# A change to a kernel

A Trainium2 kernel in raw Bass for eight cores. Each change is traced through the code before it is run; then its result is given, and at the end why.

## The inputs

From the reference program:

~~~python
D_MODEL = 1024
BATCH = 8
SEQ = 2048
DEPTH = 2
MIX_WIDTH = D_MODEL // 2
RET_HEADS = 4
RET_V_DIM = MIX_WIDTH // RET_HEADS
RET_QK_DIM = RET_V_DIM // 2
RET_CHUNK = 128
SC_WIDTH = MIX_WIDTH
SC_KERNEL = 3
CF_WIDTH = MIX_WIDTH
CF_KERNEL = 31
N_BRANCH = 3
D_FF = int(round(8 * D_MODEL / 3 / 256)) * 256
FFN_KERNEL = 3
ROPE_BASE = 10000.0
EPS = 1e-6
IN_SIZES = [RET_HEADS * RET_QK_DIM, RET_HEADS * RET_QK_DIM, MIX_WIDTH, MIX_WIDTH,
            SC_WIDTH, SC_WIDTH, SC_WIDTH, CF_WIDTH, CF_WIDTH, N_BRANCH * D_MODEL]
IN_WIDTH = sum(IN_SIZES)
def setup_inputs(seed: int = 0) -> dict:
    key = jax.random.key(seed)
    ks = jax.random.split(key, 20)
    f32 = jnp.float32
    def w(k, shape, fan_in):
        return jax.random.normal(k, shape, f32) * (fan_in ** -0.5)
    def gain(k, shape):
        return 1.0 + 0.02 * jax.random.normal(k, shape, f32)
    def small(k, shape):
        return 0.01 * jax.random.normal(k, shape, f32)
    L = DEPTH
    return {
        "x": jax.random.normal(ks[0], (BATCH, SEQ, D_MODEL), f32),
        "norm_mix_pre": gain(ks[1], (L, D_MODEL)),
        "norm_mix_post": gain(ks[2], (L, D_MODEL)),
        "norm_ffn_pre": gain(ks[3], (L, D_MODEL)),
        "norm_ffn_post": gain(ks[4], (L, D_MODEL)),
        "w_in": w(ks[5], (L, D_MODEL, IN_WIDTH), D_MODEL),
        "w_ret_out": w(ks[6], (L, MIX_WIDTH, D_MODEL), MIX_WIDTH),
        "sc_conv_w": w(ks[7], (L, SC_KERNEL, SC_WIDTH), SC_KERNEL),
        "w_sc_out": w(ks[8], (L, SC_WIDTH, D_MODEL), SC_WIDTH),
        "cf_conv_w": w(ks[9], (L, CF_KERNEL, CF_WIDTH), CF_KERNEL),
        "cf_conv_b": small(ks[10], (L, CF_WIDTH)),
        "cf_ln_g": gain(ks[11], (L, CF_WIDTH)),
        "cf_ln_b": small(ks[12], (L, CF_WIDTH)),
        "w_cf_out": w(ks[13], (L, CF_WIDTH, D_MODEL), CF_WIDTH),
        "w_o": w(ks[14], (L, D_MODEL, D_MODEL), D_MODEL),
        "w_up": w(ks[15], (L, D_MODEL, 2 * D_FF), D_MODEL),
        "ffn_conv_w": w(ks[16], (L, FFN_KERNEL, 2 * D_FF), FFN_KERNEL),
        "w_down": w(ks[17], (L, D_FF, D_MODEL), D_FF),
    }
~~~

## The kernel

This version passes the check below. Parts that the changes do not touch are left out, as marked.

~~~python
import numpy as np
import concourse.bass as bass
import concourse.mybir as mybir
from concourse.bass_utils import run_bass_kernel_spmd
F32 = mybir.dt.float32
BF16 = mybir.dt.bfloat16
AF = mybir.ActivationFunctionType
ALU = mybir.AluOpType
D = 1024
SEQ = 2048
NL = 2
NFF = 22
# ... lines 13 to 15 left out
PV_MIXPRE, PV_FFNPRE, PV_SCW, PV_CFW, PV_CFB, PV_LNG, PV_LNB, PV_FGW, PV_FVW = 0, 8, 16, 28, 156, 160, 164, 168, 234
NPV = 300
# ... lines 18 to 22 left out
def weight_blocks():
    blocks = [("q", 8, 512), ("k", 8, 512), ("v", 8, 512), ("g", 8, 512)]
    blocks += [("cf%d" % j, 8, 256) for j in range(4)]
# ... lines 26 to 36 left out
def prep_layer_stream(inp, l):
# ... lines 38 to 46 left out
    for j in range(4):
        s = slice(j * 128, (j + 1) * 128)
        parts["sc%d" % j] = np.concatenate([w_in[:, 1536:2048][:, s], w_in[:, 2048:2560][:, s], w_in[:, 2560:3072][:, s]], axis=1)
        parts["cf%d" % j] = np.concatenate([w_in[:, 3072:3584][:, s], w_in[:, 3584:4096][:, s]], axis=1)
# ... lines 51 to 53 left out
    for f in range(8):
        s = slice(f * 128, (f + 1) * 128)
# ... lines 56 to 62 left out
    for j in range(NFF):
        s = slice(j * 128, (j + 1) * 128)
# ... lines 65 to 74 left out
def prep_pv(inp, l):
# ... lines 76 to 85 left out
    pv[:, PV_CFB:PV_CFB + 4] = fm(inp["cf_conv_b"][l], 4)
# ... lines 87 to 116 left out
class Sem:
    def __init__(self, nc, name):
# ... lines 119 to 121 left out
        self.at = {}
    def inc(self, key, by=1):
        self.n += by
        self.at[key] = self.n
        return by
    def note(self, key):
        self.at[key] = self.n
    def count(self, key):
        return self.at.get(key, 0)
class Sketch:
    def wait_ge(self, *a):
        return self
    def then_inc(self, *a):
        return self
# ... lines 136 to 139 left out
class Eng:
# ... lines 141 to 143 left out
    def wait_ge(self, sem, key):
        v = sem.count(key)
        if self.past.get(sem.name, 0) < v:
            self.past[sem.name] = v
            self.e.wait_ge(sem.h, v)
class Banks:
    def __init__(self, first):
        self.first = first
        self.at = {}
        self.reset()
    def reset(self):
        self.g = 0
        self.freed = [self.first] * 8
    def take(self, key, sem, freed_key, n=1):
        if n == 2:
            self.g += self.g % 2
        b = self.g % 8
        self.g += n
        free = self.freed[b:b + n]
        self.freed[b:b + n] = [(sem, freed_key)] * n
        self.at[key] = b
        return b, (free[0] if n == 1 else free)
def build():
    nc = bass.Bass("TRN2", target_bir_lowering=False, dynamic_dma_scratch_size=16384)
    blocks, offs, WCOLS = weight_blocks()
    x_d = nc.dram_tensor("x", [SEQ, D], F32, kind="ExternalInput").ap()
    wst_d = nc.dram_tensor("wst", [NL, 128, WCOLS], F32, kind="ExternalInput").ap()
    pv_d = nc.dram_tensor("pv", [128, NL, NPV], F32, kind="ExternalInput").ap()
    gbc_d = nc.dram_tensor("gbc", [NL, 4, 128, D], F32, kind="ExternalInput").ap()
    cst_d = nc.dram_tensor("cst", [128, NCST], F32, kind="ExternalInput").ap()
# ... lines 174 to 179 left out
    PV = nc.alloc_sbuf_tensor("PVt", [128, NL, NPV], F32)
# ... lines 181 to 183 left out
    ONEC = nc.alloc_sbuf_tensor("ONEC", [128, 128], BF16)
# ... lines 185 to 194 left out
    PS = nc.alloc_psum_tensor("PS", [128, 8, 512], F32)
    ARENA = nc.alloc_sbuf_tensor("arena", [128, 105 * 512], BF16)
    def place(kb, shape, dtype):
        n = int(np.prod(shape))
        o = int(kb * 512)
        a = ARENA[:, o:o + n * (2 if dtype == F32 else 1)]
        if dtype == F32:
            a = a.bitcast(F32)
        if len(shape) == 1:
            return a
        if len(shape) == 2:
            return a.rearrange("p (a b) -> p a b", a=shape[0])
        return a.rearrange("p (a b c) -> p a b c", a=shape[0], b=shape[1])
    ART, AST, ACFT = place(0, [4, 1024], BF16), place(8, [4, 1024], BF16), place(16, [4, 1024], BF16)
    QT, KT, QXT = place(24, [2, 1024], BF16), place(28, [2, 1024], BF16), place(32, [2, 1024], BF16)
    ROPE = [place(66, [2, 512], F32), place(36, [2, 512], F32)]
    T1, T2 = [place(40 + 2 * i, [512], F32) for i in range(2)], [place(44 + 2 * i, [512], F32) for i in range(2)]
    CX, SB = [place(48 + 2 * i, [512], F32) for i in range(2)], [place(48 + 2 * i, [512], F32) for i in range(2)]
    VB, SG = [place(52 + i, [512], BF16) for i in range(2)], [place(54 + i, [512], BF16) for i in range(2)]
    KZ, SMK = [place(56 + i, [256], BF16) for i in range(2)], [place(58 + i, [512], BF16) for i in range(2)]
# ... lines 215 to 221 stand in the diff
    MT = place(24, [8, 1024], BF16)
    SGM = [place(40 + 2 * i, [512], F32) for i in range(3)]
    MM_, TM = [place(46 + 2 * i, [512], F32) for i in range(2)], [place(50 + 2 * i, [512], F32) for i in range(2)]
    WD, ACTT = place(0, [NFF, 1024], BF16), place(44, [NFF, 1024], BF16)
    ACC = [[place(88 + 8 * i + 4 * gv, [1024], F32) for gv in range(2)] for i in range(2)]
    PN = {"f": [place(76 + 4 * i, [1024], F32) for i in range(2)], "m": [place(88 + 4 * i, [1024], F32) for i in range(2)]}
    HN = {"f": [place(84 + 2 * i, [1024], BF16) for i in range(2)], "m": [place(96 + 2 * i, [1024], BF16) for i in range(2)]}
    SQ = {"f": [place(72 + 2 * i, [1024], BF16) for i in range(2)], "m": [place(100 + 2 * i, [1024], BF16) for i in range(2)]}
# ... lines 230 to 237 left out
    for i, (s, name) in enumerate(stream):
        size = 2 * offs[name][1] * offs[name][2]
        if top + size > RING_B:
            top = 0
        lies.append((top, top + size))
        over.append(max([j for j in range(i) if lies[j][0] < top + size and lies[j][1] > top], default=-1))
        top += size
# ... lines 245 to 249 left out
    with nc.cleanup_on_exit():
        cst_in, pv_in, wd_in = Sem(nc, "cst_in"), Sem(nc, "pv_in"), Sem(nc, "wd_in")
        gpost_in, gpre_in = Sem(nc, "gpost_in"), Sem(nc, "gpre_in")
        x_in = [Sem(nc, "x_in%d" % i) for i in range(8)]
# ... lines 254 to 256 left out
        sh_in = [Sem(nc, "sh_in%d" % i) for i in range(4)]
        pre_mm, qk_mm, ret_mm, sc_mm = Sem(nc, "pre_mm"), Sem(nc, "qk_mm"), Sem(nc, "ret_mm"), Sem(nc, "sc_mm")
        cf_mm, ln_mm, mrg_mm, y_mm, up_mm = Sem(nc, "cf_mm"), Sem(nc, "ln_mm"), Sem(nc, "mrg_mm"), Sem(nc, "y_mm"), Sem(nc, "up_mm")
        pre_act, ret_act, sc_act, cf_act = Sem(nc, "pre_act"), Sem(nc, "ret_act"), Sem(nc, "sc_act"), Sem(nc, "cf_act")
# ... lines 261 to 263 left out
        cf_dve, ln_dve, mrg_dve, post_dve = Sem(nc, "cf_dve"), Sem(nc, "ln_dve"), Sem(nc, "mrg_dve"), Sem(nc, "post_dve")
        up_dve = Sem(nc, "up_dve")
        pre_pool, post_pool, ret_pool, up_pool = Sem(nc, "pre_pool"), Sem(nc, "post_pool"), Sem(nc, "ret_pool"), Sem(nc, "up_pool")
        sems = [cst_in, pv_in, wd_in, gpost_in, gpre_in, *x_in, *rope_in, *ring_in, *out_sent, *sh_in,
                pre_mm, qk_mm, ret_mm, sc_mm, cf_mm, ln_mm, mrg_mm, y_mm, up_mm,
                pre_act, ret_act, sc_act, cf_act, ln_act, mrg_act, post_act, up_act,
                cst_dve, pre_dve, qk_dve, ret_dve, sc_dve, cf_dve, ln_dve, mrg_dve, post_dve, up_dve,
                pre_pool, post_pool, ret_pool, up_pool, ln_pool]
        banks = Banks((cst_in, "none"))
        def bank(key):
            return PS[:, banks.at[key], :]
        def pair(key):
            b = banks.at[key]
            return PS[:, b:b + 2, :].rearrange("p a b -> p (a b)")
        def bank_b(key):
            return PS[:, banks.at[key], :].bitcast(BF16)[:, 0:512]
        def bank_w(key):
            return PS[:, banks.at[key], :].bitcast(BF16)
        HS = [0, 2, 1, 3]
        def tensor_prog(pe):
# ... lines 284 to 288 left out
            def transposes(s, sub, t, spare=None):
                k = (s, sub, t)
                if spare is None:
                    b, free = banks.take(("tr",) + k, pre_act, k + ("ht",))
                    pe.wait_ge(*free)
                else:
                    banks.at[("tr",) + k] = spare
# ... lines 296 to 303 left out
            def qk(s):
                for pt in range(2):
                    for which in ("q", "k"):
# ... lines 307 to 309 left out
                        for c in range(2):
                            for half in range(2):
                                key = (s, which, pt, c, half)
                                b, free = banks.take(("qk",) + key, qk_dve, key)
                                pe.wait_ge(*free)
                                for kc in range(8):
                                    t = pe.e.matmul(PS[:, b, :], lhsT=W[:, kc, half * 256 + c * 128:half * 256 + (c + 1) * 128],
# ... lines 317 to 322 left out
            def ret_front(s, i):
                l, hf = s % 2, s // 2
                n = hf * 8 + i
                tok = slice(i * 128, (i + 1) * 128)
# ... lines 327 to 330 left out
                b, free = banks.take(("v",) + k, ret_act, k + ("v",))
                pe.wait_ge(*free)
                for kc in range(8):
                    t = pe.e.matmul(PS[:, b, :], lhsT=HT[:, kc, tok], rhs=Wv[:, kc, :], start=kc == 0, stop=kc == 7)
                t.then_inc(ret_mm.h, ret_mm.inc(k + ("v",)))
                block_ready(s, "g")
                b, free = banks.take(("g",) + k, ret_act, k + ("g",))
                pe.wait_ge(*free)
                for kc in range(8):
                    t = pe.e.matmul(PS[:, b, :], lhsT=HT[:, kc, tok], rhs=Wg[:, kc, :], start=kc == 0, stop=kc == 7)
                t.then_inc(ret_mm.h, ret_mm.inc(k + ("g",)))
                b, free = banks.take(("kt",) + k, ret_dve, k + ("kz",))
                pe.wait_ge(*free)
# ... lines 344 to 347 left out
                for ab in range(2):
                    b, free = banks.take(("s%d" % ab,) + k, ret_dve, k + ("sm%d" % ab,))
                    pe.wait_ge(*free)
                for h in range(4):
                    o = HS[h]
                    rows = slice((h % 2) * 64, (h % 2) * 64 + 64)
                    t = pe.e.matmul(bank(("s%d" % (o // 2),) + k)[:, (o % 2) * 128:(o % 2) * 128 + 128],
                                    lhsT=KT[rows, h // 2, tok], rhs=QT[rows, h // 2, tok], start=True, stop=True)
                t.then_inc(ret_mm.h, ret_mm.inc(k + ("s",)))
            def ret_out(s, i):
                l, hf = s % 2, s // 2
                n = hf * 8 + i
                tok = slice(i * 128, (i + 1) * 128)
                k = (s, i)
                for ab in range(2):
                    b, free = banks.take(("o%d" % ab,) + k, ret_act, k + ("on",))
                    pe.wait_ge(*free)
                pe.wait_ge(ret_act, k + ("v",))
                pe.wait_ge(ret_dve, k + ("sm1",))
                if n > 0:
                    pe.wait_ge(ret_dve, before(s, i) + ("rb",))
                    pe.wait_ge(qk_dve, (s, "qx", i // 4))
                for h in range(4):
                    o = HS[h]
                    rows = slice((h % 2) * 64, (h % 2) * 64 + 64)
                    out = bank(("o%d" % (o // 2),) + k)[:, (o % 2) * 128:(o % 2) * 128 + 128]
                    t = pe.e.matmul(out, lhsT=SMK[i % 2][:, o * 128:(o + 1) * 128], rhs=VB[i % 2][:, h * 128:(h + 1) * 128],
                                    start=True, stop=n == 0)
                    if n > 0:
                        t = pe.e.matmul(out, lhsT=QXT[rows, h // 2, tok], rhs=RB[rows, l, h // 2, :], start=False, stop=True)
                t.then_inc(ret_mm.h, ret_mm.inc(k + ("o",)))
                if n < 15:
                    b, free = banks.take(("kv",) + k, ret_dve, k + ("rs",))
                    pe.wait_ge(*free)
                    pe.wait_ge(ret_dve, k + ("kz",))
                    for p in range(2):
                        t = pe.e.matmul(PS[:, b, p * 256:(p + 1) * 256], lhsT=KZ[i % 2][:, p * 128:(p + 1) * 128],
                                        rhs=VB[i % 2][:, p * 256:(p + 1) * 256], start=True, stop=True)
                    t.then_inc(ret_mm.h, ret_mm.inc(k + ("kv",)))
            def ret_tail(s, i):
                k = (s, i)
                b, free = banks.take(("at",) + k, ret_act, k + ("art",))
                pe.wait_ge(*free)
                pe.wait_ge(ret_dve, k + ("aa",))
                for k4 in range(4):
                    t = pe.e.transpose(out=bank_b(("at",) + k)[:, k4 * 128:(k4 + 1) * 128],
# ... lines 394 to 409 stand in the diff
                for pt in range(2):
                    for c in range(3):
                        key = (s, j, pt, c)
                        b, free = banks.take(("sc",) + key, sc_dve if c == 2 else sc_act, key)
                        pe.wait_ge(*free)
                        for kc in range(8):
                            t = pe.e.matmul(PS[:, b, :], lhsT=W[:, kc, c * 128:(c + 1) * 128],
# ... lines 417 to 419 left out
            def sc_tail(s, j):
                for pt in range(2):
                    key = (s, j, pt, "u")
                    b, free = banks.take(("sc",) + key, sc_dve, key)
                    pe.wait_ge(*free)
                    pe.wait_ge(sc_dve, (s, j, 1, 2))
                    for t3 in range(3):
                        t = pe.e.matmul(PS[:, b, :], lhsT=DGS[j % 2][:, t3, :], rhs=PJ[j % 2][:, pt * 512 + t3:pt * 512 + t3 + 512],
# ... lines 428 to 436 left out
            def cf_front(s, j, pt):
                W = ring(s, "cf%d" % j)
                block_ready(s, "cf%d" % j)
                for c in range(2):
                    key = (s, j, pt, c)
                    b, free = banks.take(("cf",) + key, cf_dve, (s, j, pt))
                    if c == 1:
                        banks.freed[b] = (cf_act, key)
                    pe.wait_ge(*free)
                    for kc in range(8):
                        t = pe.e.matmul(PS[:, b, :], lhsT=W[:, kc, c * 128:(c + 1) * 128],
                                        rhs=HT[:, kc, pt * 512:(pt + 1) * 512], start=kc == 0, stop=kc == 7)
# ... lines 449 to 467 stand in the diff
                    b, free = banks.take(("ln",) + key, ln_act if what == "m" else ln_dve, (s, "msq") if what == "m" else (s, "var"), 2)
                    for f in free:
                        pe.wait_ge(*f)
# ... lines 471 to 477 stand in the diff
                for f in range(8):
                    W = ring(s, "gb%d" % f)
                    Wg = W[:, 0, 0:3072].rearrange("p (k n) -> p k n", n=384)
                    Wb = W[:, 0, 3072:4608].rearrange("p (k n) -> p k n", n=384)
                    block_ready(s, "gb%d" % f)
                    for pt in range(2):
                        sl = slice(pt * 512, (pt + 1) * 512)
                        for br in range(3):
                            key = (s, f, pt, br)
                            b, free = banks.take(("mg",) + key, mrg_act, key)
                            pe.wait_ge(*free)
                            for kc in range(8):
                                t = pe.e.matmul(PS[:, b, :], lhsT=Wg[:, kc, br * 128:(br + 1) * 128], rhs=HT[:, kc, sl],
                                                start=kc == 0, stop=kc == 7)
                            t.then_inc(mrg_mm.h, mrg_mm.inc(key + ("g",)))
                            b, free = banks.take(("my",) + key, mrg_dve, key)
                            pe.wait_ge(*free)
                            if br == 0:
                                pe.wait_ge(ret_act, (s, 7, "art"))
# ... lines 497 to 500 left out
                            for k4 in range(4):
                                t = pe.e.matmul(PS[:, b, :], lhsT=Wb[:, k4, br * 128:(br + 1) * 128], rhs=AB[br][:, k4, sl],
# ... lines 503 to 505 left out
            def wo(s):
                for t in range(8):
                    k = (s, "f", t)
                    pe.wait_ge(mrg_dve, (s, 7, t // 4, 2, "mt"))
                    b, free = banks.take(("y",) + k, post_dve, k + ("t",), 2)
                    for f in free:
                        pe.wait_ge(*f)
                    for h in range(2):
                        Wo = ring(s, "wo%d" % h)
                        block_ready(s, "wo%d" % h)
                        for kc in range(8):
                            y = pe.e.matmul(PS[:, b + h, :], lhsT=MT[:, kc, t * 128:(t + 1) * 128], rhs=Wo[:, kc, :],
# ... lines 518 to 523 left out
            def up(s):
                def take(j):
                    at = []
                    for gv in range(2):
                        b, free = banks.take(("up", s, j, gv), up_dve, (s, j, gv), 2)
                        for f in free:
                            pe.wait_ge(*f)
                        at.append(b)
                    return at
                def half(at, j, gv, pt):
                    W = ring(s, "up%d" % j)
                    for kc in range(8):
                        u = pe.e.matmul(PS[:, at[gv] + pt, :], lhsT=W[:, kc, gv * 128:(gv + 1) * 128],
# ... lines 537 to 541 left out
                at = [take(0), take(1)]
                spare = [at[1][0] + 1, at[1][1] + 1, at[1][0] + 1]
# ... lines 544 to 546 left out
                half(at[0], 0, 0, 0)
                half(at[0], 0, 1, 0)
                transposes(s, "f", late[0], spare[0])
                block_ready(s, "up1")
                half(at[1], 1, 0, 0)
                transposes(s, "f", late[1], spare[1])
                half(at[1], 1, 1, 0)
# ... lines 554 to 556 left out
                for j in range(2):
                    for gv in range(2):
                        half(at[j], j, gv, 1)
                for j in range(2, NFF):
                    block_ready(s, "up%d" % j)
                    at = take(j)
                    for gv in range(2):
                        for pt in range(2):
                            half(at, j, gv, pt)
            def down(s):
                for t in range(8):
                    k = (s + 1, "m", t)
                    b, free = banks.take(("y",) + k, post_dve, k + ("t",), 2)
                    for f in free:
# ... lines 571 to 573 left out
                    for h in range(2):
                        for kc in range(NFF):
                            y = pe.e.matmul(PS[:, b + h, :], lhsT=ACTT[:, kc, t * 128:(t + 1) * 128], rhs=WD[:, kc, h * 512:(h + 1) * 512],
# ... lines 577 to 579 left out
                        transposes(s + 1, "m", t - LAG["f"])
                y_mm.note(("down", s))
            pe.wait_ge(cst_dve, "idb")
            for t in range(8 - LAG["f"]):
                transposes(0, "m", t)
# ... lines 585 to 591 stand in the diff
                wo(s)
                up(s)
                down(s)
        def scalar_prog(act):
            def square_y(k):
# ... lines 597 to 599 left out
                act.e.activation(out=SQ[k[1]][t % 2], in_=pair(("y",) + k), func=AF.Square, scale=1.0 / 32.0,
                                 accum_out=NRM[:, 0, t:t + 1]).then_inc(post_act.h, post_act.inc(k))
            def square_x(k):
                s, sub, t = k
                if s in (0, 2) and sub == "m":
                    act.wait_ge(x_in[t], s)
# ... lines 606 to 608 left out
                act.e.activation(out=HN[sub][t % 2], in_=X[:, t, :], func=AF.Square, scale=1.0 / 32.0,
# ... lines 610 to 627 left out
            def ret_front(s, i):
# ... lines 629 to 631 left out
                act.e.activation(out=VB[i % 2], in_=bank(("v",) + k), func=AF.Copy).then_inc(ret_act.h, ret_act.inc(k + ("v",)))
                act.wait_ge(ret_mm, k + ("g",))
                act.wait_ge(ret_dve, (s, i - 2, "aa"))
                act.e.activation(out=SG[i % 2], in_=bank(("g",) + k), func=AF.Silu).then_inc(ret_act.h, ret_act.inc(k + ("g",)))
            def ret_norm(s, i):
                k = (s, i)
                act.wait_ge(ret_dve, k + ("nmr",))
                for h in range(4):
                    o = HS[h]
                    a = act.e.activation(out=ON[i % 2][:, h * 128:(h + 1) * 128],
                                         in_=bank(("o%d" % (o // 2),) + k)[:, (o % 2) * 128:(o % 2) * 128 + 128],
                                         func=AF.Identity, scale=SM[:, 4 + h:5 + h], bias=SM[:, 12 + h:13 + h])
                a.then_inc(ret_act.h, ret_act.inc(k + ("on",)))
            def ret_tail(s, i):
                k = (s, i)
                act.wait_ge(ret_mm, k + ("at",))
                act.e.activation(out=ART[:, :, i * 128:(i + 1) * 128], in_=bank_b(("at",) + k).rearrange("p (k n) -> p k n", n=128),
                                 func=AF.Copy).then_inc(ret_act.h, ret_act.inc(k + ("art",)))
            def sc_front(s, j):
                for pt in range(2):
# ... lines 652 to 654 left out
                    act.e.activation(out=BJ[j % 2][:, pt * 512:(pt + 1) * 512], in_=bank(("sc",) + key + (0,)), func=AF.Copy
# ... lines 656 to 658 left out
                    act.e.activation(out=CX[pt], in_=bank(("sc",) + key + (1,)), func=AF.Copy
                                     ).then_inc(sc_act.h, sc_act.inc(key + (1,)))
            def cf_front(s, j, pt):
                key = (s, j, pt, 1)
                act.wait_ge(cf_mm, key)
# ... lines 664 to 681 stand in the diff
                act.e.activation(out=RSTD, in_=pair(("ln", s, "m")), func=AF.Square).then_inc(ln_act.h, ln_act.inc((s, "msq")))
            def ln_root(s):
                act.wait_ge(ln_dve, (s, "var"))
                act.e.activation(out=RSTD, in_=RSTD, func=AF.Ln).then_inc(ln_act.h, ln_act.inc((s, "log")))
                act.wait_ge(ln_act, (s, "log"))
                act.e.activation(out=RSTD, in_=RSTD, func=AF.Exp, scale=-0.5).then_inc(ln_act.h, ln_act.inc((s, "rstd")))
            def ln_silu(s, j):
                l = s % 2
                act.wait_ge(ln_pool, (s, j))
                act.e.activation(out=ACFT[:, j, :], in_=LNT[j % 2], func=AF.Silu, scale=PV[:, l, PV_LNG + j:PV_LNG + j + 1],
                                 bias=PV[:, l, PV_LNB + j:PV_LNB + j + 1]).then_inc(ln_act.h, ln_act.inc((s, "c", j)))
            def merge(s):
                for f in range(8):
                    for pt in range(2):
                        for br in range(3):
# ... lines 697 to 699 left out
                            act.e.activation(out=SGM[br], in_=bank(("mg",) + key), func=AF.Tanh, scale=0.5).then_inc(mrg_act.h, mrg_act.inc(key))
            def up(s):
                l, hf = s % 2, s // 2
                for j in range(NFF):
                    for gv, col in ((0, PV_FGW), (1, PV_FVW)):
# ... lines 705 to 708 left out
                        a = act.e.activation(out=ACC[j % 2][gv], in_=pair(("up",) + key), func=AF.Copy, scale=PV[:, l, c:c + 1])
# ... lines 710 to 713 left out
                    act.e.activation(out=ACC[j % 2][0], in_=ACC[j % 2][0], func=AF.Silu).then_inc(up_act.h, up_act.inc((s, j, "s")))
            for t in range(8):
                square_x((0, "m", t))
                if t >= 1:
                    evict((0, "m", t - 1))
# ... lines 719 to 733 stand in the diff
                for j in range(4):
                    if j < 3:
                        sc_front(s, j + 1)
                    ln_silu(s, j)
                merge(s)
# ... lines 739 to 741 left out
        def vector_prog(dve):
# ... lines 743 to 769 left out
            def qk(s):
                for pt in range(2):
                    dve.wait_ge(rope_in[pt], s)
                    rp = ROPE[pt]
                    for which in ("q", "k"):
                        dst = QT if which == "q" else KT
                        for c in range(2):
                            key = (s, which, pt, c)
                            dve.wait_ge(qk_mm, key + (0,))
                            dve.e.tensor_tensor(out=T1[c], in0=bank(("qk",) + key + (0,)), in1=rp[:, 0, :], op=ALU.mult
                                                ).then_inc(qk_dve.h, qk_dve.inc(key + (0,)))
                            dve.wait_ge(qk_mm, key + (1,))
                            dve.e.tensor_tensor(out=T2[c], in0=bank(("qk",) + key + (1,)), in1=rp[:, 1, :], op=ALU.mult
# ... lines 783 to 786 left out
                            if which == "q":
                                dve.wait_ge(qk_dve, (s, "rope", which, pt, c))
                                for r4 in range(4):
                                    cs = slice(pt * 512 + r4 * 128, pt * 512 + (r4 + 1) * 128)
# ... lines 791 to 793 left out
            def ret_front(s, i):
# ... lines 795 to 803 left out
                for ab in range(2):
                    dve.e.tensor_tensor(out=SMK[i % 2][:, ab * 256:(ab + 1) * 256], in0=bank(("s%d" % ab,) + k)[:, 0:256],
                                        in1=dmask[:, ab * 256:(ab + 1) * 256], op=ALU.mult
                                        ).then_inc(ret_dve.h, ret_dve.inc(k + ("sm%d" % ab,)))
            def ret_state(s, i):
# ... lines 809 to 811 left out
                if n < 15:
# ... lines 813 to 817 left out
                    for p in range(2):
                        for jj in range(2):
                            rows = slice(jj * 64, (jj + 1) * 64)
                            t = dve.e.scalar_tensor_tensor(
                                out=RS[rows, l, p, :], in0=RS[rows, l, p, :], scalar=CST[rows, C_GC + p:C_GC + p + 1],
                                in1=bank(("kv",) + k)[rows, p * 256 + jj * 128:p * 256 + (jj + 1) * 128], op0=ALU.mult, op1=ALU.add)
# ... lines 824 to 828 left out
                dve.wait_ge(ret_act, (s, i - 1, "on"))
                for h in range(4):
                    o = HS[h]
                    t = dve.e.bn_stats(out=SM[:, 40 + h * 6:46 + h * 6],
                                       in_=bank(("o%d" % (o // 2),) + k)[:, (o % 2) * 128:(o % 2) * 128 + 128])
# ... lines 834 to 838 left out
            def ret_norm(s, i):
# ... lines 840 to 845 left out
                dve.wait_ge(ret_act, k + ("on",))
                dve.wait_ge(ret_act, k + ("g",))
                dve.wait_ge(ret_mm, (s, i - 2, "at"))
                dve.e.tensor_tensor(out=AA[i % 2], in0=ON[i % 2], in1=SG[i % 2], op=ALU.mult).then_inc(ret_dve.h, ret_dve.inc(k + ("aa",)))
            def sc_front(s, j):
# ... lines 851 to 858 left out
                for t3 in range(3):
                    c = PV_SCW + j * 3 + t3
                    dve.e.tensor_scalar(out=DGS[j % 2][:, t3, :], in0=ident_f, scalar1=PV[:, l, c:c + 1], scalar2=None, op0=ALU.mult)
                for pt in range(2):
# ... lines 863 to 865 left out
                    dve.e.tensor_tensor(out=P[:, 2 + pt * 512:2 + (pt + 1) * 512], in0=bank(("sc",) + key + (2,)), in1=CX[pt], op=ALU.mult
# ... lines 867 to 869 left out
            def sc_tail(s, j):
                for pt in range(2):
# ... lines 872 to 874 left out
                    dve.e.tensor_tensor(out=AST[:, j, pt * 512:(pt + 1) * 512], in0=bank(("sc",) + key + ("u",)),
                                        in1=BJ[j % 2][:, pt * 512:(pt + 1) * 512], op=ALU.mult
                                        ).then_inc(sc_dve.h, sc_dve.inc(key + ("u",)))
            def cf_taps(s):
                l = s % 2
                dve.wait_ge(cf_mm, (s - 1, 3, 1, "u"))
                dve.wait_ge(qk_dve, (s, "rope", "k", 1, 1))
                for j in range(4):
                    w = PV[:, l, PV_CFW + j * 32:PV_CFW + (j + 1) * 32]
                    t = dve.e.tensor_tensor(out=WT[:, j], in0=CST[:, C_DL:C_DL + 32].unsqueeze(1).to_broadcast([128, 32, 32]),
                                            in1=w.unsqueeze(2).to_broadcast([128, 32, 32]), op=ALU.mult)
                t.then_inc(cf_dve.h, cf_dve.inc((s, "wt")))
            def cf_front(s, j, pt):
                l, hf = s % 2, s // 2
                if pt == 0:
                    dve.e.memset(G[:, j, 1054:1056], 0.0)
                    if hf == 0:
                        dve.e.memset(G[:, j, 0:30], 0.0)
                    else:
                        dve.e.tensor_copy(out=G[:, j, 0:30], in_=GH[:, l, j, :])
                key = (s, j, pt)
                dve.wait_ge(cf_mm, key + (0,))
                dve.wait_ge(cf_act, key + (1,))
                dve.e.scalar_tensor_tensor(out=G[:, j, 30 + pt * 512:30 + (pt + 1) * 512], in0=SB[pt], scalar=1.0, in1=bank(("cf",) + key + (0,)),
                                           op0=ALU.add, op1=ALU.mult).then_inc(cf_dve.h, cf_dve.inc(key))
                if pt == 1:
                    dve.wait_ge(cf_dve, (s, j, 1))
                    dve.e.tensor_copy(out=GH[:, l, j, :], in_=G[:, j, 1024:1054]).then_inc(cf_dve.h, cf_dve.inc((s, j, "gh")))
            def ln_var(s):
                dve.wait_ge(ln_mm, (s, "e2"))
                dve.wait_ge(ln_act, (s, "msq"))
                dve.e.scalar_tensor_tensor(out=RSTD, in0=pair(("ln", s, "e2")), scalar=EPS, in1=RSTD, op0=ALU.add, op1=ALU.subtract
                                           ).then_inc(ln_dve.h, ln_dve.inc((s, "var")))
            def ln_center(s, j):
# ... lines 909 to 915 stand in the diff
                        m = MM_[pt]
                        for br in range(3):
                            key = (s, f, pt, br)
                            dve.wait_ge(mrg_mm, key + ("y",))
                            dve.wait_ge(mrg_act, key)
                            out = m if br == 0 else TM[br - 1]
                            dve.e.scalar_tensor_tensor(out=out, in0=SGM[br], scalar=1.0, in1=bank(("my",) + key), op0=ALU.add, op1=ALU.mult
# ... lines 923 to 930 left out
            def halos(s):
                l = s % 2
                w = PV[:, l, PV_FGW:PV_FGW + 6 * NFF].rearrange("p (g j t) -> p g j t", g=2, t=3)
# ... lines 934 to 943 left out
            def up(s):
# ... lines 945 to 948 left out
                for j in range(NFF):
                    for gv, col in ((0, PV_FGW), (1, PV_FVW)):
# ... lines 951 to 954 left out
                        dve.e.scalar_tensor_tensor(out=acc[:, 1:1024], in0=u[:, 0:1023], scalar=PV[:, l, c + 1:c + 2], in1=acc[:, 1:1024],
                                                   op0=ALU.mult, op1=ALU.add).then_inc(up_dve.h, up_dve.inc(key + (1,)))
                        dve.wait_ge(up_dve, key + (1,))
                        v = dve.e.scalar_tensor_tensor(out=acc[:, 2:1024], in0=u[:, 0:1022], scalar=PV[:, l, c:c + 1], in1=acc[:, 2:1024],
# ... lines 959 to 970 left out
            dve.e.memset(ONEC[:], 1.0 / 512.0).then_inc(cst_dve.h, cst_dve.inc("idb"))
            for t in range(8):
                pre((0, "m", t))
            dve.wait_ge(pv_in, "pv")
            for s in range(NS):
                if s >= 2:
# ... lines 977 to 987 stand in the diff
                sc_front(s, 0)
                for j in range(4):
                    if j < 3:
                        sc_front(s, j + 1)
                    ln_center(s, j)
# ... lines 993 to 997 left out
        def pool_prog(pool):
            loaded = [0]
            def used(i):
# ... lines 1001 to 1007 left out
                if name.startswith("cf"):
                    return cf_mm, ("block", i)
# ... lines 1010 to 1014 left out
            def load(i):
                s, name = stream[i]
                o, kc, n = offs[name]
                lo, hi = lies[i]
                if over[i] >= 0:
                    pool.wait_ge(*used(over[i]))
                if i >= 8:
                    pool.wait_ge(*used(i - 8))
                pool.e.dma_start(out=RING[:, lo // 2:hi // 2].rearrange("p (a b) -> p a b", b=512),
                                 in_=wst_d[s % 2, :, o:o + kc * n].rearrange("p (a b) -> p a b", b=512)
                                 ).then_inc(ring_in[i % 8].h, ring_in[i % 8].inc(i, 16))
            def load_after(done):
                while loaded[0] < len(stream) and max(over[loaded[0]], loaded[0] - 8) <= done:
                    load(loaded[0])
                    loaded[0] += 1
            def root(dst, src, n, sem, key, eps=EPS):
                pool.e.tensor_scalar(out=dst, in0=src, scalar1=eps, scalar2=None, op0=ALU.add).then_inc(sem.h, sem.inc(key + ("eps",)))
                pool.wait_ge(sem, key + ("eps",))
                pool.e.tensor_tensor(out=dst, in0=dst, in1=HALF[:, 0:n], op=ALU.pow).then_inc(sem.h, sem.inc(key))
# ... lines 1034 to 1041 left out
            def boundary(s, sub):
                for t in range(8):
                    root_y((s, sub, t))
                    if s < NS and t >= 1:
                        root_x((s, sub, t - 1))
                if s < NS:
# ... lines 1048 to 1053 stand in the diff
            for s in range(NS):
                load_after(block_no[(s, "q")])
                load_after(block_no[(s, "k")])
                for i in range(8):
                    pool.wait_ge(ret_dve, (s, i, "mv"))
# ... lines 1059 to 1061 left out
                for j in range(4):
                    load_after(block_no[(s, "sc%d" % j)])
                    pool.wait_ge(ln_dve, (s, "d", j))
                    pool.wait_ge(ln_act, (s, "rstd"))
                    pool.e.tensor_tensor(out=LNT[j % 2], in0=LNT[j % 2], in1=RSTD, op=ALU.mult).then_inc(ln_pool.h, ln_pool.inc((s, j)))
# ... lines 1067 to 1086 left out
        def sync_prog(sp):
            def x_load(s, t):
                n = s // 2 * 8 + t
                sp.e.dma_start(out=X[:, t, :], in_=x_d[n * 128:(n + 1) * 128, :]).then_inc(x_in[t].h, x_in[t].inc(s, 16))
            def gains(s, sub):
                if sub == "f":
                    sp.e.dma_start(out=GPOST[:], in_=gbc_d[s % 2, 1]).then_inc(gpost_in.h, gpost_in.inc((s, sub), 16))
                    sp.e.dma_start(out=GPRE[:], in_=gbc_d[s % 2, 2]).then_inc(gpre_in.h, gpre_in.inc((s, sub), 16))
                    return
                if s > 0:
                    sp.e.dma_start(out=GPOST[:], in_=gbc_d[(s - 1) % 2, 3]).then_inc(gpost_in.h, gpost_in.inc((s, sub), 16))
                if s < NS:
                    sp.e.dma_start(out=GPRE[:], in_=gbc_d[s % 2, 0]).then_inc(gpre_in.h, gpre_in.inc((s, sub), 16))
            def rope(s, pt):
                c = s // 2 * 1024 + pt * 512
# ... lines 1102 to 1109 stand in the diff
            rope(0, 1)
            sp.e.dma_start(out=PV[:], in_=pv_d).then_inc(pv_in.h, pv_in.inc("pv", 16))
            for s in range(NS):
                sp.wait_ge(pre_dve, (s, "m", 7, "hn"))
                gains(s, "f")
                for j in range(4):
                    sp.wait_ge(cf_dve, (s, j, "gh"))
                    for d in range(4):
                        for c in range(4):
                            sp.e.dma_start(out=SH[j][d * 32:(d + 1) * 32, c, :], in_=G[c * 32:(c + 1) * 32, j, d:d + 1052]
                                           ).then_inc(sh_in[j].h, sh_in[j].inc(s, 16))
                sp.wait_ge(pre_dve, (s, "f", 7, "hn"))
                gains(s + 1, "m")
# ... lines 1123 to 1141 left out
        banks.reset()
# ... lines 1143 to 1174 left out
~~~

## The check

Each version is built for the chip and then run in the instruction-level simulator with its race detector on. The run must end, and the outputs must be finite and agree with the reference within bounds. A version can fail by a data race, a semaphore race, a deadlock, NaN or inf, wrong values, a read of memory that it has not written, or a refusal by the build. The simulator fills memory that was never written with NaN and refuses most reads of bytes that still belong to an earlier tile.

## Change 1, to the kernel above

~~~diff
--- before.py
+++ after.py
@@ -215,7 +215,8 @@
     ON, AA = [place(60 + 2 * i, [512], F32) for i in range(2)], [place(64 + i, [512], BF16) for i in range(2)]
     PJ, BJ = [place(66 + 3 * i, [1026], BF16) for i in range(2)], [place(72 + 2 * i, [1024], BF16) for i in range(2)]
     DGS = [place(76 + i, [3, 128], BF16) for i in range(2)]
-    G, CB, CSQ = place(78, [4, 1056], BF16), place(24, [4, 1024], BF16), place(32, [4, 1024], BF16)
+    G, CB = place(78, [4, 1056], BF16), [place(24 + 2 * j, [1024], BF16) for j in range(4)]
+    CSQ = [place(kb, [1024], BF16) for kb in (36, 38, 32, 34)]
     SH = [place(kb, [4, 1052], BF16) for kb in (88, 96.25, 66, 8)]
     WT = place(40, [4, 32, 32], BF16)
     MU, RSTD, LNT = place(88, [1024], F32), place(92, [1024], F32), [place(96 + 4 * i, [1024], F32) for i in range(2)]
@@ -394,16 +395,22 @@
                                        in_=AA[i % 2][:, k4 * 128:(k4 + 1) * 128], identity=IDB[:])
                 t.then_inc(ret_mm.h, ret_mm.inc(k + ("at",)))
             def ret(s):
+                cf_front(s, 0, 0)
                 for i in range(8):
                     ret_front(s, i)
-                    if i == 7:
+                    if i < 7:
+                        cf_front(s, (i + 1) // 2, (i + 1) % 2)
+                    else:
                         for name in ("v", "g"):
                             ret_mm.note(("block", block_no[(s, name)]))
+                        cf_conv(s, 0)
+                    ret_out(s, i)
                     if i >= 1:
                         ret_tail(s, i - 1)
-                    cf_front(s, i // 2, i % 2)
-                    ret_out(s, i)
+                cf_conv(s, 1)
+                cf_conv(s, 2)
                 ret_tail(s, 7)
+                cf_conv(s, 3)
             def sc_front(s, j):
                 W = ring(s, "sc%d" % j)
                 block_ready(s, "sc%d" % j)
@@ -449,19 +456,18 @@
                     t.then_inc(cf_mm.h, cf_mm.inc(key))
                 if pt == 1:
                     cf_mm.note(("block", block_no[(s, "cf%d" % j)]))
-            def cf(s):
-                for j in range(4):
-                    for pt in range(2):
-                        key = (s, j, pt, "u")
-                        b, free = banks.take(("cf",) + key, cf_act, (s, j, pt, "csq"))
-                        pe.wait_ge(*free)
-                        pe.wait_ge(sh_in[j], s)
-                        pe.wait_ge(cf_dve, (s, "wt"))
-                        for p in range(8):
-                            for c in range(4):
-                                t = pe.e.matmul(PS[c * 32:(c + 1) * 32, b, :], lhsT=WT[:, j, c * 8 + p, :],
-                                                rhs=SH[j][:, c, pt * 512 + 4 * p:pt * 512 + 4 * p + 512], start=p == 0, stop=p == 7)
-                        t.then_inc(cf_mm.h, cf_mm.inc(key))
+            def cf_conv(s, j):
+                for pt in range(2):
+                    key = (s, j, pt, "u")
+                    b, free = banks.take(("cf",) + key, cf_act, (s, j, pt, "csq"))
+                    pe.wait_ge(*free)
+                    pe.wait_ge(sh_in[j], s)
+                    pe.wait_ge(cf_dve, (s, "wt"))
+                    for p in range(8):
+                        for c in range(4):
+                            t = pe.e.matmul(PS[c * 32:(c + 1) * 32, b, :], lhsT=WT[:, j, c * 8 + p, :],
+                                            rhs=SH[j][:, c, pt * 512 + 4 * p:pt * 512 + 4 * p + 512], start=p == 0, stop=p == 7)
+                    t.then_inc(cf_mm.h, cf_mm.inc(key))
             def ln(s):
                 for what, src in (("m", CB), ("e2", CSQ)):
                     key = (s, what)
@@ -471,7 +477,7 @@
                     for pt in range(2):
                         pe.wait_ge(cf_act, (s, 3, pt, "csq"))
                         for j in range(4):
-                            t = pe.e.matmul(PS[:, b + pt, :], lhsT=ONEC[:], rhs=src[:, j, pt * 512:(pt + 1) * 512], start=j == 0, stop=j == 3)
+                            t = pe.e.matmul(PS[:, b + pt, :], lhsT=ONEC[:], rhs=src[j][:, pt * 512:(pt + 1) * 512], start=j == 0, stop=j == 3)
                     t.then_inc(ln_mm.h, ln_mm.inc(key))
             def merge(s):
                 AB = [ART, AST, ACFT]
@@ -585,7 +591,6 @@
             for s in range(NS):
                 qk(s)
                 ret(s)
-                cf(s)
                 ln(s)
                 sc(s)
                 merge(s)
@@ -664,18 +669,17 @@
                 if j > 0:
                     act.wait_ge(cf_dve, (s, j - 1, pt))
                 act.e.activation(out=SB[pt], in_=bank(("cf",) + key), func=AF.Tanh, scale=0.5).then_inc(cf_act.h, cf_act.inc(key))
-            def cf(s):
+            def cf_conv(s, j):
                 l = s % 2
-                for j in range(4):
-                    bias = PV[:, l, PV_CFB + j:PV_CFB + j + 1]
-                    for pt in range(2):
-                        key = (s, j, pt)
-                        sl = slice(pt * 512, (pt + 1) * 512)
-                        act.wait_ge(cf_mm, key + ("u",))
-                        act.e.activation(out=CB[:, j, sl], in_=bank(("cf",) + key + ("u",)), func=AF.Identity, bias=bias
-                                         ).then_inc(cf_act.h, cf_act.inc(key + ("cb",)))
-                        act.e.activation(out=CSQ[:, j, sl], in_=bank(("cf",) + key + ("u",)), func=AF.Square, bias=bias
-                                         ).then_inc(cf_act.h, cf_act.inc(key + ("csq",)))
+                bias = PV[:, l, PV_CFB + j:PV_CFB + j + 1]
+                for pt in range(2):
+                    key = (s, j, pt)
+                    sl = slice(pt * 512, (pt + 1) * 512)
+                    act.wait_ge(cf_mm, key + ("u",))
+                    act.e.activation(out=CB[j][:, sl], in_=bank(("cf",) + key + ("u",)), func=AF.Identity, bias=bias
+                                     ).then_inc(cf_act.h, cf_act.inc(key + ("cb",)))
+                    act.e.activation(out=CSQ[j][:, sl], in_=bank(("cf",) + key + ("u",)), func=AF.Square, bias=bias
+                                     ).then_inc(cf_act.h, cf_act.inc(key + ("csq",)))
             def ln_mean(s):
                 act.wait_ge(ln_mm, (s, "m"))
                 act.e.activation(out=MU, in_=pair(("ln", s, "m")), func=AF.Copy).then_inc(ln_act.h, ln_act.inc((s, "mu")))
@@ -719,15 +723,22 @@
             evict((0, "m", 7))
             act.wait_ge(pv_in, "pv")
             for s in range(NS):
+                cf_front(s, 0, 0)
                 for i in range(8):
                     ret_front(s, i)
                     if i >= 1:
                         ret_norm(s, i - 1)
+                    if i < 7:
+                        cf_front(s, (i + 1) // 2, (i + 1) % 2)
+                    else:
+                        cf_conv(s, 0)
+                    if i >= 1:
                         ret_tail(s, i - 1)
-                    cf_front(s, i // 2, i % 2)
+                cf_conv(s, 1)
                 ret_norm(s, 7)
+                cf_conv(s, 2)
                 ret_tail(s, 7)
-                cf(s)
+                cf_conv(s, 3)
                 ln_mean(s)
                 sc_front(s, 0)
                 ln_root(s)
@@ -909,7 +920,7 @@
                 dve.wait_ge(ln_act, (s, "mu"))
                 if j >= 2:
                     dve.wait_ge(ln_act, (s, "c", j - 2))
-                dve.e.tensor_tensor(out=LNT[j % 2], in0=CB[:, j, :], in1=MU, op=ALU.subtract).then_inc(ln_dve.h, ln_dve.inc((s, "d", j)))
+                dve.e.tensor_tensor(out=LNT[j % 2], in0=CB[j], in1=MU, op=ALU.subtract).then_inc(ln_dve.h, ln_dve.inc((s, "d", j)))
             def merge(s):
                 for f in range(8):
                     for pt in range(2):
@@ -977,11 +988,13 @@
                     ret_dve.at[("state", s)] = ret_dve.count((s - 2, 7, "rb"))
                 qk(s)
                 cf_taps(s)
+                cf_front(s, 0, 0)
                 for i in range(8):
                     ret_front(s, i)
                     if i >= 1:
                         ret_norm(s, i - 1)
-                    cf_front(s, i // 2, i % 2)
+                    if i < 7:
+                        cf_front(s, (i + 1) // 2, (i + 1) % 2)
                     ret_state(s, i)
                 ret_norm(s, 7)
                 ln_var(s)
@@ -1048,6 +1061,11 @@
                     root_x((s, sub, 7))
             pool.e.memset(HALF[:], -0.5).then_inc(ret_pool.h, ret_pool.inc("half"))
             pool.wait_ge(ret_pool, "half")
+            for b in range(4):
+                if b > 0:
+                    pool.wait_ge(x_in[3 if b == 1 else 7], 0)
+                load(b)
+                loaded[0] += 1
             load_after(-1)
             for t in range(8):
                 root_x((0, "m", t))
@@ -1102,8 +1120,8 @@
                 sp.e.dma_start(out=ROPE[pt], in_=rope_d[:, :, c:c + 512].rearrange("t p n -> p t n")
                                ).then_inc(rope_in[pt].h, rope_in[pt].inc(s, 16))
             x_load(0, 0)
+            gains(0, "m")
             sp.e.dma_start(out=CST[:], in_=cst_d).then_inc(cst_in.h, cst_in.inc("cst", 16))
-            gains(0, "m")
             for t in range(1, 8):
                 x_load(0, t)
             rope(0, 0)
~~~

### Trace

1. Hunks in order.
 - Placement: CB becomes four [1024] BF16 tiles at KiB 24, 26, 28, 30. CSQ becomes four at 36, 38, 32, 34.
 - PE `ret`: `cf_front(s, 0, 0)` moves ahead of the loop, later ones run one index early and before `ret_out`. `ret_tail(s, i - 1)` moves behind `ret_out`. `cf_conv` 0 to 3 are spread over trip 7 and the tail. This alters the order of `banks.take`.
 - PE `cf` becomes `cf_conv(s, j)`; `ln` indexes `src[j]`; the call `cf(s)` goes.
 - ACT: `cf_conv(s, j)` and a new loop order.
 - DVE: `in0=CB[j]`; `cf_front` one index early.
 - Pool: blocks 0 to 3 load one by one, blocks 1 to 3 behind x_in[3] and x_in[7].
 - SP: `gains(0, "m")` goes before the CST load.

2. CB and CSQ now get written while the retention is still running. QT is 24–28, KT 28–32, QXT 32–36, ROPE[1] 36–40. Does ACT's CB[0] (24–26) land on QT that is still read? ACT waits for `cf_mm` (s,0,0,"u"), whose matmuls follow `ret_front(s, 7)` on PE, the last reader of QT and KT there. The Trainium skill's TensorE page states that matmuls start and complete in program order, so those reads are done. DVE reads QT for QXT; PE waited for `qk_dve (s, "qx", i // 4)` in `ret_out(s, 4)`, earlier still. CB[0] closes there, and CB[1] to CB[3] come later.

3. CSQ[0] and CSQ[1] cover ROPE[1], read only by DVE in `qk`. The conv waits for `cf_dve (s, "wt")`, which DVE issues after `qk` and behind a wait on the last "rope" key. CSQ[2] (32–34) covers QXT[:, 0], last read in `ret_out(s, 7)`. `cf_conv(s, 2)` follows that on PE, so its "u" count covers the read. CSQ[3] follows likewise. The out-of-order list (36, 38, 32, 34) is what makes this hold: convolution 0 runs before `ret_out(s, 7)`, and its square goes to 36.

4. SH[3] (8 to 16.22) and SH[2] (66 to 74.22) are filled after the "gh" key, now one trip earlier. The "gh" copy still depends on PE's `cf_front` of this s, behind `qk(s)` and the previous `down`. The later writers of PJ, BJ and AST run on ACT and DVE after `ln_mean` or `ln_var`, which wait for `ln_mm`, issued after all four convolutions. Nothing found here.

5. Bank order. `take` with n=1 moves through the eight banks in turn, so each take waits for the release of the take eight places before. The new PE sequence after `qk`, numbered:
 - 1–2: cf(0,0) c0, c1.
 - 3–7: trip 0 v, g, kt, s0, s1.
 - 8–9: cf(0,1). 10–12: o0, o1, kv of trip 0.
 - 13–17: trip 1 v, g, kt, s0, s1.
 - 18–19: cf(1,0). 20–22: o0, o1, kv of trip 1. 23: at of trip 0.
 - 24–28: trip 2 v, g, kt, s0, s1.

6. Trip 1 first. Take 17 (s1) follows take 9, cf c1, freed by `cf_act`: done on ACT before its trip 1. Take 18 follows take 10, o0 of trip 0, freed by `ret_act (s,0,"on")`. ACT reaches `ret_norm(s, 0)` after `ret_front(s, 1)`, and DVE's `ret_front(s, 1)` needs only scores already issued at take 17. That closes. Takes 20 to 23 follow kv(0), v(1), g(1) and kt(1), each released by an instruction that needs nothing later from PE.

7. Trip 2. Take 24 follows 16 (s0 of trip 1, "sm0"), 25 follows 17 ("sm1"), 26 follows 18 (`cf_dve`), 27 follows 19 (`cf_act`). Take 28 is s1 of trip 2 and follows take 20, o0 of trip 1. That was registered by `banks.take(("o%d" % ab,) + k, ret_act, k + ("on",))` with k = (s, 1). So inside `ret_front(s, 2)`, before any score matmul, PE waits for `ret_act (s,1,"on")`. Could `past` skip the wait? ACT's count order is v(2), g(2), then on(1); PE has so far waited for nothing beyond trip 1's values, so the wait is emitted.

8. Can "on" of trip 1 arrive? ACT in trip 2 runs `ret_front(s, 2)`, for which v(2) and g(2) are already issued, then `ret_norm(s, 1)`, which begins `act.wait_ge(ret_dve, k + ("nmr",))`. That count comes from DVE. DVE's order for i = 2 is `ret_front(s, i)`, then `ret_norm(s, i - 1)`, then `cf_front`, then `ret_state`. DVE's `ret_front(s, 2)` ends with the SMK products, which read `bank(("s%d" % ab,) + k)` and so need `ret_mm (s,2,"s")`, incremented only after the last score matmul. PE has not issued it: it stands at take 28.

9. Where is "nmr" produced? The line is left out. It is a `ret_dve` key, so DVE increments it. It feeds `bias=SM[:, 12 + h:13 + h]` beside the scale that Pool's root appears to supply after `pool.wait_ge(ret_dve, (s, i, "mv"))`. Two places are possible: the hidden tail of `ret_state(s, 1)` or the hidden head of `ret_norm(s, 1)`, just above `dve.wait_ge(ret_act, k + ("on",))`. The five hidden lines after `bn_stats` fit an aggregation that ends in "mv". The six at the head of `ret_norm` fit a Pool wait and the "nmr" product. On that reading the cycle is complete: PE take 28 → ACT on(1) → DVE nmr(1) → DVE sm(2) in front of it on the same in-order queue → PE scores(2), behind take 28.

10. Did the old order have the same cycle? Old trip: v, g, kt, s0, s1, at, cf, cf, o0, o1, kv. Eight before s1 of trip 2 stands cf c1 of trip 1; o0 of trip 1 is met first by the at take, after the scores. So moving `ret_tail` behind `ret_out` brought the o bank inside the next `ret_front`. The cycle is new, and it does not depend on timing.

11. The rest, briefly. Pool waits for x_in[3] and x_in[7] at s = 0; SP issues those loads without waiting for Pool in the printed lines. `gains(0, "m")` and CST have separate semaphores, so the swap changes no count. `src[j][:, ...]` and `CB[j]` match the new lists in all printed uses.

12. Weighing: the overlays of steps 2 to 4 are ordered. The bank rotation of steps 7 to 9 should stop PE, ACT and DVE in the third trip of s = 0 on every schedule. The one reservation is the unseen "nmr" line. The forecast is a deadlock.

Verdict before the run: it deadlocks (chance of passing: 7 in 100).

### Result

The version deadlocked.

~~~text
DeadlockException: Deadlock detected!
simulate(): machine quiescent with 5 timeline(s) still parked — deadlock:
  Core 0: DVE waits for PE, PE waits for ACT, ACT waits for DVE.
  Core 0: DVE is stuck at I-15779 (EventSemaphore, just before kernel.py:816): ret_mm (Sem137) is 16 and must be >= 17. PE I-498 (Matmult, kernel.py:355) would add 1, but comes 4 instructions after I-494, where PE is stuck; 205 more instructions would add to it.
  Core 0: PE is stuck at I-494 (EventSemaphore, just before kernel.py:355): ret_act (Sem145) is 8 and must be >= 9. ACT I-13213 (Activation, kernel.py:646) would add 1, but comes 4 instructions after I-13209, where ACT is stuck; 119 more instructions would add to it.
  Core 0: ACT is stuck at I-13209 (EventSemaphore, just before kernel.py:646): ret_dve (Sem156) is 18 and must be >= 21. DVE I-15780 (TensorTensor, kernel.py:816) would add 1, but comes 1 instruction after I-15779, where DVE is stuck; 266 more instructions would add to it.
  Core 0: SP is stuck at I-20858 (EventSemaphore, just before kernel.py:1137): cf_dve (Sem158) is 5 and must be >= 7. DVE I-15789 (TensorScalarPtr, kernel.py:909) would add 1, but comes 10 instructions after I-15779, where DVE is stuck; 46 more instructions would add to it.
  Core 0: PL is stuck at I-19572 (EventSemaphore, just before kernel.py:1044): ret_dve (Sem156) is 18 and must be >= 26. DVE I-15780 (TensorTensor, kernel.py:816) would add 1, but comes 1 instruction after I-15779, where DVE is stuck; 266 more instructions would add to it.
~~~

## Trying a fix

Steps 7 to 10 hold. PE I-494 waits for `ret_act` 9 and reads 8; ACT I-13209 waits for `ret_dve` 21 and reads 18; DVE I-15779 waits for `ret_mm` 17 and reads 16. A repair must keep both o banks behind the next scores; `ret_tail` before `ret_out` does.

~~~diff
--- before.py
+++ after.py
@@ -405,7 +405,7 @@
                             ret_mm.note(("block", block_no[(s, name)]))
                         cf_conv(s, 0)
-                    ret_out(s, i)
                     if i >= 1:
                         ret_tail(s, i - 1)
+                    ret_out(s, i)
                 cf_conv(s, 1)
                 cf_conv(s, 2)
~~~

In steady trips s1 now reuses the bank of the at take two trips back, and the two cf takes reuse o0 and o1 of the previous trip, after the scores. In trip 7 the convolution takes likewise meet only releases already reachable. The number of takes before `ln` is unchanged, so the later rotation stays. The risk left is a race of the early CB, CSQ or SH writes that the deadlock hid, or a wait in a left-out line; both look unlikely. Chance of passing: 85 in 100.

The patched version passed the check.

The run confirms that the wait cycle is gone and that the early overlays, Pool loads and SP order pass together; no hunk was tested alone, and no chip ran it. The patch cures the fault but gives up `ret_tail` behind `ret_out`. "must keep" is too strong: by the code, DVE's `ret_norm` before `ret_front` would break the same cycle (not run; the head of `ret_norm` is left out). "two trips back" is wrong: at(0), take 20, is taken in trip 1, one trip before s1's take 28.

## Why change 1 failed

A take waits for the release registered by the last take of its bank, here the one eight places earlier, and that release must be reachable without work that the waiting engine has yet to issue. The rule comes from `Banks.take` and the in-order programs. Before the change the "at" take came ahead of the cf and o takes, so s1 followed a cf bank and the o banks came round only after the scores.

By the code the waits can never be met, and the PSUM page makes ScalarE and VectorE queues strict FIFO, so a chip would hang too (not run).

The trace in hindsight. Steps 7 and 8 decided it, and they hold, as does step 10's comparison with the old order. Step 9 rested on left-out lines for the place of "nmr". The message settles that: ACT needs 21 while DVE stands at 18, and the two SMK products of trip 2 bring it only to 20, so nmr comes after both, as the trace read it. The overlay checks of steps 2 to 4 were not tested by the run that stopped early; the patched version keeps those overlays and passed.

To carry over. When a change moves a call that takes a bank from a rotating set, recount which earlier take each later one follows, and check that its release does not need, through any in-order queue, work that the waiting engine has yet to issue.
